# A change to a kernel

A Trainium2 kernel in Tile for eight cores. Each change is traced through the code before it is run; then its result is given, and at the end why.

## The inputs

From the reference program:

~~~python
D_MODEL = 1024
BATCH = 1
SEQ = 512
DEPTH = 2
D_MIX = D_MODEL
GROUP = D_MIX // 4
HEAD_DIM = 64
N_HEADS = GROUP // HEAD_DIM
D_IN = 10 * GROUP
CONV_WIDTH = 31
RET_CHUNK = 128
RET_ROT_THETA = 10000.0
MOBA_BLOCK = 256
MOBA_TOPK = 3
MOBA_QCHUNK = 64
ROPE_THETA = 500000.0
ROT_DIM = HEAD_DIM // 4
POOL_WINDOWS = (2, 4, 8, 16)
POOL_GROUP = GROUP // len(POOL_WINDOWS)
D_FF = -(-8 * D_MODEL // (3 * 256)) * 256
NEG = -1e30
kernel_name = "hybrid_parallel_conv_ret_moba_pool"
_drawn_inputs = setup_float32
def setup_float32(seed: int = 0) -> dict:
    key = jax.random.key(0)
    ks = jax.random.split(key, 24)
    f32 = jnp.float32
    nrm = lambda k, shp, sc: jax.random.normal(k, shp, f32) * sc
    L = DEPTH
    return {
        "x": nrm(ks[0], (BATCH, SEQ, D_MODEL), 1.0),
        "attn_pre_g": 1.0 + nrm(ks[1], (L, D_MODEL), 0.05),
        "w_in": nrm(ks[2], (L, D_MODEL, D_IN), D_MODEL ** -0.5),
        "conv_w": nrm(ks[3], (L, CONV_WIDTH, GROUP), CONV_WIDTH ** -0.5),
        "conv_b": nrm(ks[4], (L, GROUP), 0.02),
        "conv_ln_g": 1.0 + nrm(ks[5], (L, GROUP), 0.05),
        "conv_ln_b": nrm(ks[6], (L, GROUP), 0.02),
        "ret_gn_g": 1.0 + nrm(ks[7], (L, GROUP), 0.05),
        "ret_gn_b": nrm(ks[8], (L, GROUP), 0.02),
        "pool_w": nrm(ks[9], (L, len(POOL_WINDOWS), POOL_GROUP, POOL_GROUP), POOL_GROUP ** -0.5),
        "pool_b": nrm(ks[10], (L, GROUP), 0.02),
        "pool_scale": 1.0 + nrm(ks[11], (L, GROUP), 0.1),
        "w_out": nrm(ks[12], (L, D_MIX, D_MODEL), D_MIX ** -0.5),
        "attn_post_g": 1.0 + nrm(ks[13], (L, D_MODEL), 0.05),
        "ffn_pre_g": 1.0 + nrm(ks[14], (L, D_MODEL), 0.05),
        "w_gate": nrm(ks[15], (L, D_MODEL, D_FF), D_MODEL ** -0.5),
        "w_up": nrm(ks[16], (L, D_MODEL, D_FF), D_MODEL ** -0.5),
        "w_down": nrm(ks[17], (L, D_FF, D_MODEL), D_FF ** -0.5),
        "ffn_post_g": 1.0 + nrm(ks[18], (L, D_MODEL), 0.05),
    }
def setup_float32(seed=0):
    import zlib
    import numpy as np
    out = dict(_drawn_inputs(seed))
    spreads = {}
    factors = {'conv_ln_b': 4.734, 'ret_gn_b': 5.349, 'pool_b': 2.938}
    for name, (base, spread) in spreads.items():
        noise = np.random.default_rng([zlib.crc32(name.encode()), seed]).standard_normal(out[name].shape)
        drawn = base * np.exp(spread * noise) if base else spread * noise
        out[name] = __import__('jax').numpy.asarray(drawn.astype(out[name].dtype))
    for name, factor in factors.items():
        out[name] = (out[name] * factor).astype(out[name].dtype)
    return out
def setup_inputs():
    return {k: jnp.asarray(v).astype(jnp.bfloat16) for k, v in setup_float32(0).items()}
~~~

## The kernel

This version passes the check below.

~~~python
import ml_dtypes
import numpy as np
import concourse.bass as bass
from concourse import mybir
BF = mybir.dt.bfloat16
F32 = mybir.dt.float32
ACT = mybir.ActivationFunctionType
ALU = mybir.AluOpType
GROUPS = [list(range(8))]
AX = ("core_a", "core_b", "hbm")
HX = ("core_b", "hbm")
D = 1024
S = 512
T = 64
L = 2
FF = 352
MT = (128, 128, 96)
HP = (1, 2, 2, 3)
SPLIT = ((0, 5), (5, 8))
PIECES = (3, 2, 2, 1)
P0 = 32
LN_EXP = "natural_log_exp_and_others"
SILU = "silu_and_others"
OFF = {}
_o = 0
for _n, _w in (("rt", 128), ("cos", 512), ("sin", 512), ("dec", 1280), ("a0", 144), ("a1", 144), ("mq", 128),
               ("mt", 128), ("ones_l", 64)):
    OFF[_n] = (_o, _w)
    _o += _w
NB = _o
NF = 6
def input_shard_spec():
    return {
        "x": (None, AX, None),
        "conv_w": (None, None, AX),
        "conv_b": (None, AX),
        "ret_gn_g": (None, HX),
        "ret_gn_b": (None, HX),
        "pool_w": (None, HX, None, None),
        "pool_b": (None, HX),
        "pool_scale": (None, HX),
        "w_gate": (None, None, AX),
        "w_up": (None, None, AX),
        "w_down": (None, AX, None),
    }
def _tables():
    tb = np.zeros((8, 128, NB), np.float32)
    tf = np.zeros((8, 128, NF), np.float32)
    pos = np.arange(S, dtype=np.float64)
    p = np.arange(128)
    for c in range(8):
        ret = c < 4
        h = c % 4
        def put(name, val):
            o, w = OFF[name]
            tb[c, : val.shape[0], o : o + val.shape[1]] = val
        rot, theta = (64, 10000.0) if ret else (16, 500000.0)
        half = rot // 2
        inv = 1.0 / theta ** (np.arange(0, rot, 2) / rot)
        ang = pos[None, :] * inv[:, None]
        cs, sn = np.ones((64, S)), np.zeros((64, S))
        cs[:half] = cs[half:rot] = np.cos(ang)
        sn[:half] = sn[half:rot] = np.sin(ang)
        R = np.zeros((64, 64))
        for i in range(half):
            R[i, i + half] = -1.0
            R[i + half, i] = 1.0
        rt = np.zeros((128, 128))
        rt[:64, :64] = R.T
        rt[64:, 64:] = R.T
        put("rt", rt)
        put("cos", np.concatenate([cs, cs]))
        put("sin", np.concatenate([sn, sn]))
        col = np.arange(S)
        if ret:
            g = 1.0 - 2.0 ** (-5.0 - h)
            diff = col[None, :] - p[:, None]
            d = np.where(diff >= 0, g ** np.maximum(diff, 0) * 0.125, 0.0)
            put("dec", np.concatenate([d, d[:, :384], d[:, :128], d[:, :256]], axis=1))
        else:
            q = np.arange(128)
            put("mq", np.where(q[None, :] > p[:, None], -1e30, 0.0))
            put("mt", np.where(q[None, :] < p[:, None], -1e30, 0.0))
        w = (2, 4, 8, 16)[h]
        t = np.arange(143)
        lag = t[None, :] - p[:, None]
        inw = (lag >= 0) & (lag < w)
        a1 = np.where(inw, 1.0 / w, 0.0) - (lag == 0)
        a0 = np.where(inw, 1.0 / np.minimum(t + 1, w)[None, :], 0.0) - (lag == 0)
        put("a0", a0)
        put("a1", a1)
        ol = np.zeros((128, 64))
        ol[0:64] = 1.0 / 64 if ret else 0.0
        ol[64:128] = 0.0 if ret else 1.0 / 64
        put("ones_l", ol)
        tf[c, :, 0] = 0.0 if ret else 0.125
        tf[c, :, 1] = -30000.0 if ret else 0.0
        tf[c, :, 2] = 0.0 if ret else -1.0
        tf[c, :, 3] = 1.0 if ret else 0.0
        tf[c, :, 4] = 0.0 if ret else 1.0
        tf[c, :, 5] = 1e-5 if ret else 0.0
    return tb.astype(ml_dtypes.bfloat16), tf
def _static():
    t = np.zeros((128, 192), np.float32)
    t[:, 0:128] = np.eye(128)
    sel = np.zeros((31, 4, 8))
    for r in range(4):
        for j in range(8):
            i = 30 - 4 * j - r
            if i >= 0:
                sel[i, r, j] = 0.5
    t[0:31, 128:160] = sel.reshape(31, 32)
    t[:, 160:192] = np.tile(np.eye(32), (4, 1))
    return t.astype(ml_dtypes.bfloat16)
def kernel(tc, ins, outs):
    nc = tc.nc
    out = outs[0]
    tb_np, tf_np = _tables()
    ts = nc.inline_tensor(_static(), name="tab_st")
    tb = nc.inline_tensor(tb_np.reshape(8 * 128, NB), name="tab_bf")
    tf = nc.inline_tensor(tf_np.reshape(8 * 128, NF), name="tab_f32")
    v, a, g, pe = nc.vector, nc.scalar, nc.gpsimd, nc.tensor
    sy = nc.sync
    ET = mybir.EngineType
    with (
        tc.sbuf_pool(name="w", bufs=1) as wp,
        tc.sbuf_pool(name="act", bufs=1) as ap,
        tc.sbuf_pool(name="tmp", bufs=1) as tp,
        tc.sbuf_pool(name="t4", bufs=6) as t4,
        tc.sbuf_pool(name="t2", bufs=14) as t2p,
        tc.psum_pool(name="ps", bufs=8) as pp,
        tc.manual_schedule(engines={ET.Activation, ET.PE, ET.DVE, ET.SP}),
    ):
        def bank(name, dt=F32, shape=(128, 512)):
            return pp.tile(list(shape), dt, name=name, tag="bank")
        st = wp.tile([128, 192], BF, name="st")
        sy.dma_start(out=st[:], in_=ts[:, :])
        pid = sy.partition_id()
        xrow = wp.tile([64, D], BF, name="xrow")
        a.dma_start(out=xrow[:], in_=ins["x"][0])
        vecA = wp.tile([16, 128], BF, name="vecA")
        a.dma_start(out=vecA[:], in_=ins["attn_pre_g"].rearrange("l (k p) -> (l k) p", p=128))
        cwr = wp.tile([31, L, 32], BF, name="cwr")
        a.dma_start(out=cwr[:], in_=ins["conv_w"].rearrange("l w c -> w l c"))
        a.preload_act_table_set(LN_EXP)
        ident = st[:, 0:128]
        cf = wp.tile([128, NF], F32, name="cf")
        sy.dma_start(out=cf[:], in_=tf[bass.ds(pid * 128, 128), :])
        cb = wp.tile([128, NB], BF, name="cb")
        def C(name, rows=128):
            o, w = OFF[name]
            return cb[0:rows, o : o + w]
        def ccol(i, rows=128):
            return cf[0:rows, i : i + 1]
        vec1 = wp.tile([56, 128], BF, name="vec1")
        vec2 = wp.tile([10, 64], BF, name="vec2")
        v.memset(vec2[:], 0.0)
        for i, n in enumerate(("ret_gn_g", "ret_gn_b", "pool_b", "pool_scale")):
            g.dma_start(out=vec2[2 * i : 2 * i + 2, :], in_=ins[n][:, :])
        g.dma_start(out=vec2[8:10, 0:32], in_=ins["conv_b"][:, :])
        wpool = wp.tile([64, L, 64], BF, name="wpool")
        g.dma_start(out=wpool[:], in_=ins["pool_w"].rearrange("l o c d -> (o c) l d"))
        W_in, W_o, W_c, W_g, W_u, W_d = [], [], [], [], [], []
        hbase = sy.snap(pid * 64 + (pid // 4) * 768 + 512)
        cbase = sy.snap(pid * 32)
        for l in range(L):
            W_in.append(wp.tile([128, 8, 320], BF, name=f"win{l}"))
            W_c.append(wp.tile([128, 2, D], BF, name=f"wc{l}"))
            W_o.append(wp.tile([128, 8, D], BF, name=f"wo{l}"))
            W_g.append(wp.tile([128, 8, 2 * FF], BF, name=f"wg{l}"))
            W_d.append(wp.tile([128, 3, D], BF, name=f"wd{l}"))
        def load_in(l, segs=(0, 1, 2, 3), conv=True):
            w = W_in[l]
            src = ins["w_in"][l].rearrange("(k p) c -> p k c", p=128)
            for s_ in segs:
                sy.dma_start(out=w[:, :, 64 * s_ : 64 * s_ + 64], in_=src[:, :, bass.ds(hbase + 256 * s_, 64)])
            for s_ in range(2 if conv else 0):
                sy.dma_start(out=w[:, :, 256 + 32 * s_ : 288 + 32 * s_], in_=src[:, :, bass.ds(cbase + 256 * s_, 32)])
        def load_out(l):
            src = ins["w_out"][l]
            sy.dma_start(out=W_c[l][:], in_=src[0:256, :].rearrange("(s p) d -> p s d", p=128))
            sy.dma_start(out=W_o[l][0:64, :, :], in_=src[256:768, :].rearrange("(s p) d -> p s d", p=64))
            sy.dma_start(out=W_o[l][64:128, 0:4, :], in_=src[768:1024, :].rearrange("(s p) d -> p s d", p=64))
        def load_gate(l):
            sy.dma_start(out=W_g[l][:, :, 0:FF], in_=ins["w_gate"][l].rearrange("(k p) f -> p k f", p=128))
        def load_ffn(l):
            wu = ins["w_up"][l].rearrange("(k p) f -> p k f", p=128)
            sy.dma_start(out=W_g[l][:, :, FF + 32 : 2 * FF], in_=wu[:, :, 0:320])
            sy.dma_start(out=W_g[l][:, :, FF : FF + 32], in_=wu[:, :, 320:FF])
            sy.dma_start(out=W_d[l][:, 0:2, :], in_=ins["w_down"][l, 0:256, :].rearrange("(m p) d -> p m d", p=128))
            sy.dma_start(out=W_d[l][0:96, 2, :], in_=ins["w_down"][l, 256:352, :])
        load_in(0, (0, 1, 3))
        for i, n in enumerate(("attn_post_g", "ffn_pre_g", "ffn_post_g")):
            sy.dma_start(out=vec1[16 * i : 16 * i + 16, :], in_=ins[n].rearrange("l (k p) -> (l k) p", p=128))
        sy.dma_start(out=vec1[48:52, :], in_=ins["conv_ln_g"].rearrange("l (k p) -> (l k) p", p=128))
        sy.dma_start(out=vec1[52:56, :], in_=ins["conv_ln_b"].rearrange("l (k p) -> (l k) p", p=128))
        ones_rms = wp.tile([128, 128], BF, name="ones_rms")
        v.memset(ones_rms[:], 1.0 / D)
        eps6 = wp.tile([128, 1], F32, name="eps6")
        v.memset(eps6[:], 1e-6)
        eps5 = wp.tile([64, 1], F32, name="eps5")
        v.memset(eps5[:], 1e-5)
        zrow = wp.tile([1, 128], BF, name="zrow")
        v.memset(zrow[:], 0.0)
        wrm = wp.tile([128, 512], BF, name="wrm")
        v.memset(wrm[:], 0.0)
        Ka = wp.tile([128, S], BF, name="Ka")
        v.memset(Ka[64:128, :], 0.0)
        Qa = wp.tile([128, S], BF, name="Qa")
        v.memset(Qa[64:128, :], 0.0)
        VE = wp.tile([128, 4, 128], BF, name="VE")
        v.memset(VE[:, :, 64:128], 1.0)
        H4 = wp.tile([128, P0 + S], BF, name="H4")
        v.memset(H4[:, 0 : P0 + 4], 0.0)
        def warm(n):
            wb = bank("wb")
            for _ in range(n):
                pe.matmul(wb[:], ones_rms[:], wrm[:], start=True, stop=True)
        warm(5)
        ptx = bank("ptx", BF, (128, 8, T))
        for k in range(8):
            pe.transpose(ptx[:, k, :], xrow[:, 128 * k : 128 * k + 128], ident[0:64, 0:64])
        x0 = ap.tile([128, 8, T], F32, name="x0")
        pvA = bank("pvA", BF, (128, 16))
        pe.transpose(pvA[:], vecA[:], ident[0:16, 0:16])
        gcolA = wp.tile([128, L, 8], F32, name="gcolA")
        v.tensor_copy(gcolA[:], pvA[:].rearrange("p (l k) -> p l k", l=L))
        warm(3)
        gcol = wp.tile([128, 56], F32, name="gcol")
        vcol = wp.tile([64, 10], F32, name="vcol")
        gnc = wp.tile([64, 4], F32, name="gnc")
        pbs = wp.tile([64, 2], F32, name="pbs")
        cvb = wp.tile([128, 2], F32, name="cvb")
        v.memset(cvb[:], 0.0)
        Wdiag = [wp.tile([128, 8, 32], BF, name=f"wdg{l}") for l in range(L)]
        def setup():
            pv2 = bank("pv2", BF, (64, 10))
            pe.transpose(pv2[:], vec2[:], ident[0:10, 0:10])
            a.activation(vcol[:], pv2[:], ACT.Copy)
            v.tensor_scalar(gnc[:], vcol[:, 0:4], ccol(3, 64), None, op0=ALU.mult)
            v.tensor_tensor(pbs[:], vcol[:, 4:6], vcol[:, 6:8], op=ALU.mult)
            v.tensor_copy(cvb[0:32, :], vcol[0:32, 8:10])
            for l in range(L):
                pw = bank("pw", F32, (128, 8))
                for r in range(4):
                    pe.matmul(pw[32 * r : 32 * r + 32, :], cwr[:, l, :], st[0:31, 128 + 8 * r : 136 + 8 * r],
                              start=True, stop=True)
                wc = tp.tile([128, 8], F32, name=f"wcv{l}")
                a.activation(wc[:], pw[:], ACT.Copy)
                v.tensor_tensor(
                    Wdiag[l][:], st[:, 160:192].unsqueeze(1).to_broadcast([128, 8, 32]),
                    wc[:].unsqueeze(2).to_broadcast([128, 8, 32]), op=ALU.mult)
        def centre(l):
            vs = tp.tile([128, 8], F32, name="vs")
            wv = W_in[l][:, :, 128:192]
            v.reduce_sum(vs[:], wv, axis=mybir.AxisListType.X)
            v.tensor_scalar(vs[:], vs[:], ccol(3), -1.0 / 64, op0=ALU.mult, op1=ALU.mult)
            v.tensor_tensor(wv, wv, vs[:].unsqueeze(2).to_broadcast([128, 8, 64]), op=ALU.add)
        def rstd_of(parts, dt=F32):
            sq = t2p.tile([128, 8, T], BF, name="sq", tag="t2")
            ms = bank("ms", F32, (128, T))
            for src, k0, n in parts:
                a.activation(sq[:, k0 : k0 + n, :], src, ACT.Square)
                for k in range(k0, k0 + n):
                    pe.matmul(ms[:], ones_rms[:], sq[:, k, :], start=(k == 0), stop=(k == 7))
            lg = tp.tile([128, T], F32, name="lg")
            a.activation(lg[:], ms[:], ACT.Ln, bias=eps6[:])
            rs = tp.tile([128, T], dt, name=f"rs{dt}")
            a.activation(rs[:], lg[:], ACT.Exp, scale=-0.5)
            return rs
        def halves(t):
            return [(t[:, lo:hi, :], lo, hi - lo) for lo, hi in SPLIT]
        def gb(which, l, lo=0, n=8):
            ga = gcolA[:, l, :] if which == 0 else gcol[:, 16 * (which - 1) + 8 * l : 16 * (which - 1) + 8 * l + 8]
            return ga[:, lo : lo + n].unsqueeze(2).to_broadcast([128, n, T])
        def gather_h(xt, which, l, nm, nwarm):
            rs = rstd_of(halves(xt))
            warm(nwarm)
            xg = t4.tile([128, 8, T], F32, name="xg", tag="t4")
            v.tensor_tensor(xg[:], xt[:], gb(which, l), op=ALU.mult)
            hs = [ap.tile([128, w_, 8, T], BF, name=f"h{nm}_{i}") for i, w_ in enumerate(HP)]
            mine = [tp.tile([128, w_, T], BF, name=f"hm{i}") for i, w_ in enumerate(HP)]
            with tc.collective(replica_groups=GROUPS, shared_outs=[h[:] for h in hs], sems=4, stream="ag") as cc:
                k0 = 0
                for i, w_ in enumerate(HP):
                    v.tensor_tensor(mine[i][:], xg[:, k0 : k0 + w_, :],
                                    rs[:].unsqueeze(1).to_broadcast([128, w_, T]), op=ALU.mult)
                    k0 += w_
                    inc = cc.remote_dma_broadcast_einops(hs[i][:], mine[i][:], remote_sem=cc.sems[i],
                                                         repeat="R p k t -> S p k R t")
                    cc.wait_inc(cc.sems[i], inc, acquire=[hs[i][:]])
            if l == 0 and which == 0:
                v.tensor_copy(W_in[0][0:1, 0, 128:129], mine[3][0:1, 0, 0:1])
                v.tensor_copy(x0[:], xt[:])
                load_in(0, (2,), False)
                sy.dma_start(out=cb[:], in_=tb[bass.ds(pid * 128, 128), :])
            hk = []
            for i, w_ in enumerate(HP):
                hk += [hs[i][:, j] for j in range(w_)]
            return hs, hk
        def residual(parts, xt, which, l, nm, nwarm, dt=F32):
            zg = t2p.tile([128, 8, T], BF, name="zg", tag="t2")
            rs = rstd_of(parts, BF)
            warm(nwarm)
            for src, k0, n in parts:
                v.tensor_tensor(zg[:, k0 : k0 + n, :], src, gb(which, l, k0, n), op=ALU.mult)
            tt = t2p.tile([128, 8, T], BF, name="tt", tag="t2")
            xn = ap.tile([128, 8, T], dt, name=f"x{nm}{l}")
            for lo, hi in SPLIT:
                v.tensor_tensor(tt[:, lo:hi, :], zg[:, lo:hi, :], rs[:].unsqueeze(1).to_broadcast([128, hi - lo, T]),
                                op=ALU.mult)
            for lo, hi in SPLIT:
                v.tensor_tensor(xn[:, lo:hi, :], xt[:, lo:hi, :], tt[:, lo:hi, :], op=ALU.add)
            return xn
        xt = x0
        for l in range(L):
            hs, hk = gather_h(xt if l else ptx, 0, l, "a", 7 if l else 10)
            if l == 1:
                g.tensor_copy(W_g[1][0:1, 0, 0:1], hs[3][0:1, 0, 0, 0:1])
                load_gate(1)
                load_ffn(1)
            if l == 0:
                setup()
                warm(4)
                centre(0)
                g.tensor_copy(W_c[0][0:1, 0, 0:1], hs[3][0:1, 0, 0, 0:1])
                load_out(0)
            W = W_in[l]
            psC, psA, psV = bank("psC"), bank("psA"), bank("psV", F32, (128, 4, 128))
            for k in range(8):
                pe.matmul(psA[:], W[:, k, 0:128], hk[k], start=(k == 0), stop=(k == 7))
                pe.matmul(psC[:], W[:, k, 192:320], hk[k], start=(k == 0), stop=(k == 7))
            a.preload_act_table_set(SILU)
            th = t4.tile([32, S], F32, name="th", tag="t4")
            a.activation(th[:], psC[96:128, :], ACT.Tanh, scale=0.5)
            X = t2p.tile([128, S], BF, name="X", tag="t2")
            v.tensor_copy(X[:], psA[:])
            t1 = t2p.tile([128, S], BF, name="t1", tag="t2")
            v.tensor_tensor(t1[:], X[:], C("cos"), op=ALU.mult)
            v.scalar_tensor_tensor(H4[0:32, P0 : P0 + S], th[:], 1.0, psC[64:96, :], op0=ALU.add, op1=ALU.mult)
            a.activation(H4[32:64, P0 + 1 : P0 + S], H4[0:32, P0 : P0 + S - 1], ACT.Copy)
            for r in range(2, 4):
                g.tensor_copy(H4[32 * r : 32 * r + 32, P0 + r : P0 + S], H4[0:32, P0 : P0 + S - r])
            s1 = t2p.tile([64, S], BF, name="s1", tag="t2")
            a.activation(s1[:], psC[0:64, :], ACT.Silu)
            def vmm(i):
                for k in range(8):
                    pe.matmul(psV[:, i, :], hk[k][:, 2 * i : 2 * i + 2, :], W[:, k, 128:256],
                              start=(k == 0), stop=(k == 7))
            vmm(0)
            vmm(1)
            psR = bank("psR")
            pe.matmul(psR[:], C("rt"), X[:], start=True, stop=True)
            vmm(2)
            vmm(3)
            if l == 0:
                pv1 = bank("pv1", BF, (128, 56))
                pe.transpose(pv1[:], vec1[:], ident[0:56, 0:56])
            t2 = t2p.tile([128, S], BF, name="t2", tag="t2")
            v.tensor_tensor(t2[:], psR[:], C("sin"), op=ALU.mult)
            v.tensor_tensor(Qa[0:64, :], t1[0:64, :], t2[0:64, :], op=ALU.add)
            v.tensor_tensor(Ka[0:64, :], t1[64:128, :], t2[64:128, :], op=ALU.add)
            U = t2p.tile([128, 4, 64], BF, name="U", tag="t2")
            a.activation(U[:], psV[:, :, 64:128], ACT.Copy)
            a.activation(VE[:, :, 0:64], psV[:, :, 0:64], ACT.Copy)
            if l == 0:
                a.activation(gcol[:], pv1[:], ACT.Copy)
            a.preload_act_table_set(LN_EXP)
            m4 = tp.tile([128, 4], F32, name="m4")
            for i in range(4):
                n = 128 * (i + 1)
                ps = bank("psS")
                pe.matmul(ps[:, 0:n], Qa[:, 128 * i : n], Ka[:, 0:n], start=True, stop=False)
                pe.matmul(ps[:, n - 128 : n], ident, C("mq"), start=False, stop=True)
                v.reduce_max(m4[:, i : i + 1], ps[:, 0:n], axis=mybir.AxisListType.X)
            mb = tp.tile([128, 4, 128], BF, name="mb")
            v.tensor_scalar(mb[:], m4[:].unsqueeze(2).to_broadcast([128, 4, 128]), ccol(2), None, op0=ALU.mult)
            psK = bank("psK")
            for j in range(8):
                c = 32 * (j % 4)
                pe.matmul(psK[c : c + 32, :], Wdiag[l][:, j, :], H4[:, P0 - 4 * j : P0 - 4 * j + S],
                          start=(j < 4), stop=(j >= 4), skip_group_check=True)
            cv = t2p.tile([128, S], BF, name="cv", tag="t2")
            a.activation(cv[:], psK[:], ACT.Identity, bias=cvb[:, l : l + 1])
            psT, E_, R_ = [], [], []
            BL = (((0, 0),), ((1, 0), (3, 384)), ((2, 0),))
            for blocks in BL:
                ps = bank("psT")
                for ib, (j, c0) in enumerate(blocks):
                    pe.matmul(ps[:, c0 : c0 + S - 128 * j], Ka[:, 128 * j : 128 * j + 128], Qa[:, 128 * j : S],
                              start=(ib == 0), stop=False, skip_group_check=True)
                    pe.matmul(ps[:, c0 : c0 + 128], ident, C("mt"), start=False, stop=False, skip_group_check=True)
                psT.append(ps)
                E_.append(t2p.tile([128, S], BF, name="E", tag="t2"))
                R_.append(t2p.tile([128, S], BF, name="Rr", tag="t2"))
            for b, blocks in enumerate(BL):
                for j, c0 in blocks:
                    for i in range(j, 4):
                        cq = c0 + 128 * (i - j)
                        pe.matmul(psT[b][:, cq : cq + 128], mb[:, i, :], ident, start=False, stop=True,
                                  skip_group_check=True)
            psP = bank("psP")
            for j in range(4):
                n = min(143, S - 128 * j)
                pe.matmul(psP[0:64, 128 * j : 128 * j + n], U[:, j, :], C("a0" if j == 0 else "a1")[:, 0:n],
                          start=(j == 0), stop=(j == 3), skip_group_check=True)
            pl = t2p.tile([64, S], BF, name="pl", tag="t2")
            yp = t2p.tile([128, S], BF, name="yp", tag="t2")
            G1 = t2p.tile([64, S], BF, name="G1", tag="t2")
            v.tensor_scalar(G1[:], s1[:], gnc[:, l : l + 1], ccol(4, 64), op0=ALU.mult, op1=ALU.add)
            B1 = t2p.tile([64, S], BF, name="B1", tag="t2")
            v.tensor_scalar(B1[:], s1[:], gnc[:, 2 + l : 3 + l], None, op0=ALU.mult)
            Y = ap.tile([128, 8, T], BF, name="Y")
            CR = ap.tile([128, 8, T], BF, name="CR")
            Yp = ap.tile([128, 8, T], BF, name="Yp")
            with tc.collective(replica_groups=GROUPS, shared_outs=[Y[:], CR[:], Yp[:]], sems=3, stream="a2a") as cc:
                inc = cc.remote_dma_broadcast_einops(
                    CR[:], cv[:].rearrange("p (s t) -> p s t", s=8), remote_sem=cc.sems[0], rearrange="R p S t -> S p R t")
                cc.wait_inc(cc.sems[0], inc, acquire=[CR[:]])
                if l == 0:
                    g.tensor_copy(W_g[0][0:1, 0, 0:1], CR[0:1, 0, 0:1])
                    load_gate(0)
                psO = bank("psO")
                NW = (512, 512, 256)
                def do_e(b):
                    a.activation(E_[b][:, 0 : NW[b]], psT[b][:, 0 : NW[b]], ACT.Exp, scale=ccol(0), bias=ccol(1))
                def do_r(b):
                    v.tensor_tensor(R_[b][:, 0 : NW[b]], psT[b][:, 0 : NW[b]],
                                    C("dec")[:, 512 * b : 512 * b + NW[b]], op=ALU.mult)
                def pv(t, j, c0, first=False, last=False):
                    pe.matmul(psO[:, 128 * j : S], VE[:, j, :], t[:, c0 : c0 + S - 128 * j], start=first, stop=last)
                do_e(0)
                do_r(2)
                do_e(1)
                do_r(0)
                do_e(2)
                do_r(1)
                a.activation(pl[:], psP[0:64, :], ACT.Copy)
                pv(E_[0], 0, 0, first=True)
                pv(R_[2], 2, 0)
                psL = bank("psL", F32, (T, 256))
                for s_ in range(8):
                    pe.matmul(psL[:, 32 * s_ : 32 * s_ + 32], CR[:, s_, :], st[:, 160:192], start=True, stop=True)
                pv(E_[1], 1, 0)
                pv(E_[1], 3, 384)
                pv(R_[0], 0, 0)
                pv(E_[2], 2, 0)
                pv(R_[1], 1, 0)
                pv(R_[1], 3, 384, last=True)
                bst = tp.tile([T, 6], F32, name="bst")
                v.bn_stats(bst[:], psL[:])
                mv = tp.tile([T, 2], F32, name="mv")
                v.bn_aggr(mv[:], bst[:])
                psQ = bank("psQ")
                pe.matmul(psQ[0:64, :], wpool[:, l, :], pl[:], start=True, stop=True)
                warm(1)
                v.tensor_scalar(yp[64:128, :], psQ[0:64, :], vcol[0:64, 4 + l : 5 + l], vcol[0:64, 6 + l : 7 + l],
                                op0=ALU.add, op1=ALU.mult)
                inc = cc.remote_dma_broadcast_einops(
                    Yp[64:128], yp[64:128, :].rearrange("p (s t) -> p s t", s=8), remote_sem=cc.sems[1],
                    rearrange="R p S t -> S p R t")
                cc.wait_inc(cc.sems[1], inc, acquire=[Yp[64:128]])
                sqo = t2p.tile([128, S], BF, name="sqo", tag="t2")
                a.activation(sqo[:], psO[:], ACT.Square)
                l3 = tp.tile([T, 1], F32, name="l3")
                a.activation(l3[:], mv[:, 1:2], ACT.Ln, bias=eps5[:])
                r3 = tp.tile([T, 1], F32, name="r3")
                a.activation(r3[:], l3[:], ACT.Exp, scale=-0.5)
                psW = bank("psW")
                pe.matmul(psW[0:64, :], C("ones_l"), sqo[:], start=True, stop=True)
                warm(4)
                oG = t2p.tile([64, S], BF, name="oG", tag="t2")
                v.tensor_tensor(oG[:], psO[0:64, :], G1[:], op=ALU.mult)
                ln2 = t4.tile([64, S], F32, name="ln2", tag="t4")
                a.activation(ln2[:], psW[0:64, :], ACT.Ln, bias=ccol(5, 64))
                r2 = t2p.tile([64, S], BF, name="r2", tag="t2")
                a.activation(r2[:], ln2[:], ACT.Exp, scale=-0.5)
                xh = t2p.tile([T, 256], BF, name="xh", tag="t2")
                v.tensor_scalar(xh[:], psL[:], mv[:, 0:1], r3[:], op0=ALU.subtract, op1=ALU.mult)
                psY = bank("psY", BF, (128, 2, T))
                for c2 in range(2):
                    pe.transpose(psY[:, c2, :], xh[:, 128 * c2 : 128 * c2 + 128], ident[0:64, 0:64])
                xb = tp.tile([128, 2, T], F32, name="xb")
                cl = tp.tile([128, 2, T], F32, name="cl")
                for c2 in range(2):
                    v.tensor_scalar(xb[:, c2, :], psY[:, c2, :], gcol[:, 48 + 2 * l + c2 : 49 + 2 * l + c2],
                                    gcol[:, 52 + 2 * l + c2 : 53 + 2 * l + c2], op0=ALU.mult, op1=ALU.add)
                v.tensor_scalar(cl[:], xb[:], -40.0, None, op0=ALU.max)
                yr = t2p.tile([64, S], BF, name="yr", tag="t2")
                v.tensor_tensor(yr[:], oG[:], r2[:], op=ALU.mult)
                ya = t2p.tile([64, S], BF, name="ya", tag="t2")
                v.tensor_tensor(ya[:], yr[:], B1[:], op=ALU.add)
                inc = cc.remote_dma_broadcast_einops(
                    Y[0:64], ya[:].rearrange("p (s t) -> p s t", s=8), remote_sem=cc.sems[2], rearrange="R p S t -> S p R t")
                cc.wait_inc(cc.sems[2], inc, acquire=[Y[0:64]])
                g.tensor_copy(Y[64:128, 0:4, :], Yp[64:128, 4:8, :])
                if l == 0:
                    g.tensor_copy(W_g[0][0:1, 0, FF + 32 : FF + 33], Y[0:1, 0, 0:1])
                    load_ffn(0)
            e1 = tp.tile([128, 2, T], F32, name="e1")
            a.activation(e1[:], cl[:], ACT.Exp, scale=-1.0)
            e2 = tp.tile([128, 2, T], F32, name="e2")
            a.activation(e2[:], e1[:], ACT.Ln, bias=1.0)
            e3 = tp.tile([128, 2, T], F32, name="e3")
            a.activation(e3[:], e2[:], ACT.Exp, scale=-1.0)
            yc = tp.tile([128, 2, T], BF, name="yc")
            v.tensor_tensor(yc[:], xb[:], e3[:], op=ALU.mult)
            zs = [bank(f"z{c}", F32, (128, 4, T)) for c in "ab"]
            for z in zs:
                pe.matmul(z[:], zrow[:], C("cos", 1)[:, 0:256].rearrange("p (k t) -> p k t", k=4), start=True, stop=False,
                          skip_group_check=True)
            warm(6)
            def zmm(dt, w_, y_, last=False):
                pe.matmul(zs[dt // 4][:, dt % 4, :], w_[..., 128 * dt : 128 * dt + 128], y_, start=False, stop=last,
                          skip_group_check=True)
            for c2 in range(2):
                for dt in range(8):
                    zmm(dt, W_c[l][:, c2, :], yc[:, c2, :])
            for s_ in range(4):
                for dt in range(8):
                    zmm(dt, W_o[l][:, s_, :], Y[:, s_, :])
            for dt in range(8):
                for s_ in range(4, 8):
                    zmm(dt, W_o[l][0:64, s_, :], Y[0:64, s_, :], last=(s_ == 7))
            xt = residual([(zs[0][:], 0, 4), (zs[1][:], 4, 4)], xt, 1, l, "m", 6)
            hs, hk = gather_h(xt, 2, l, "f", 6)
            a.preload_act_table_set(SILU)
            if l == 0:
                g.tensor_copy(W_in[1][0:1, 0, 128:129], hs[3][0:1, 0, 0, 0:1])
                load_in(1)
                load_out(1)
            fts = [ap.tile([128, S], BF, name=f"ft{m}") for m in range(3)]
            pd0 = []
            order = (0, 2, 1)
            def dmm(pd, dt, m):
                mw = MT[m]
                pe.matmul(pd[:], W_d[l][0:mw, m, 128 * dt : 128 * dt + 128], fts[m][0:mw, :],
                          start=(m == order[0]), stop=(m == order[2]))
            for m in (0, 2, 1):
                pg, pu = bank("pg"), bank("pu")
                if m < 2:
                    for k in range(8):
                        pe.matmul(pg[:], W_g[l][:, k, 128 * m : 128 * m + 128], hk[k], start=(k == 0), stop=(k == 7))
                        pe.matmul(pu[:], W_g[l][:, k, FF + 32 + 128 * m : FF + 160 + 128 * m], hk[k],
                                  start=(k == 0), stop=(k == 7))
                    sg = t4.tile([128, S], F32, name="sg", tag="t4")
                    a.activation(sg[:], pg[:], ACT.Silu)
                    v.tensor_tensor(fts[m][:], sg[:], pu[:], op=ALU.mult)
                    continue
                for k in range(8):
                    pe.matmul(pg[:], W_g[l][:, k, 256 : FF + 32], hk[k], start=(k == 0), stop=(k == 7))
                for k in range(8):
                    c = 64 * (k % 2)
                    pe.matmul(pu[c : c + 64, :], W_g[l][:, k, FF + 288 : 2 * FF], hk[k], start=(k < 2), stop=(k >= 6),
                              skip_group_check=True)
                sg = t4.tile([128, S], F32, name="sg", tag="t4")
                a.activation(sg[0:96, :], pg[0:96, :], ACT.Silu)
                v.tensor_tensor(fts[m][64:96, :], sg[64:96, :], pg[96:128, :], op=ALU.mult)
                ua = t4.tile([64, S], F32, name="ua", tag="t4")
                a.activation(ua[:], pu[64:128, :], ACT.Copy)
                ub = t4.tile([64, S], F32, name="ub", tag="t4")
                v.tensor_tensor(ub[:], ua[:], pu[0:64, :], op=ALU.add)
                v.tensor_tensor(fts[m][0:64, :], sg[0:64, :], ub[:], op=ALU.mult)
                if l == 0:
                    centre(1)
            a.preload_act_table_set(LN_EXP)
            for dt in range(4):
                pd0.append(bank("pd"))
                for m in order[:2]:
                    dmm(pd0[dt], dt, m)
            rr = [ap.tile([128, 8, w_, T], BF, name=f"rr_{i}") for i, w_ in enumerate(PIECES)]
            with tc.collective(replica_groups=GROUPS, shared_outs=[r[:] for r in rr], sems=4, stream="rs") as cc:
                dt = 0
                for i, w_ in enumerate(PIECES):
                    sb = ap.tile([128, 8, w_, T], BF, name=f"sb_{i}")
                    for q in range(w_):
                        if dt < 4:
                            pd = pd0[dt]
                        else:
                            pd = bank("pd")
                            dmm(pd, dt, order[0])
                            dmm(pd, dt, order[1])
                        dmm(pd, dt, order[2])
                        src = pd[:].rearrange("p (s t) -> p s t", s=8)
                        if dt == 7:
                            v.tensor_copy(sb[:, 0:4, q, :], src[:, 0:4, :])
                            a.activation(sb[:, 4:8, q, :], src[:, 4:8, :], ACT.Copy)
                        elif dt % 2 == 0:
                            v.tensor_copy(sb[:, :, q, :], src)
                        else:
                            a.activation(sb[:, :, q, :], src, ACT.Copy)
                        dt += 1
                    inc = cc.remote_dma_broadcast_einops(rr[i][:], sb[:], remote_sem=cc.sems[i],
                                                         rearrange="R p S k t -> S p R k t")
                    cc.wait_inc(cc.sems[i], inc, acquire=[rr[i][:]])
                NA = PIECES[0] + PIECES[1]
                z2 = [(bank("z2a", F32, (128, NA, T)), 0, NA), (bank("z2b", F32, (128, 8 - NA, T)), NA, 8 - NA)]
                dt = 0
                for i, w_ in enumerate(PIECES):
                    t_, k0, _ = z2[i // 2]
                    for s_ in range(8):
                        pe.matmul(t_[:, dt - k0 : dt - k0 + w_, :], ident, rr[i][:, s_, :, :], start=(s_ == 0), stop=(s_ == 7))
                    dt += w_
            z2 = [(t_[:], k0, n) for t_, k0, n in z2]
            xt = residual(z2, xt, 3, l, "o", 6 if l < L - 1 else 0, F32 if l < L - 1 else BF)
        every = [ap.tile([64, 8, 128 * w_], BF, name=f"every{i}") for i, w_ in enumerate(HP)]
        fin = [tp.tile([64, 128 * w_], BF, name=f"fin{i}") for i, w_ in enumerate(HP)]
        with tc.collective(replica_groups=GROUPS, shared_outs=[e[:] for e in every], sems=4, stream="a2a") as cc:
            k0 = 0
            for i, w_ in enumerate(HP):
                pt = bank("pt", BF, (64, 128 * w_))
                for q in range(w_):
                    pe.transpose(pt[:, 128 * q : 128 * q + 128], xt[:, k0 + q, :], ident)
                k0 += w_
                if i % 2 == 0:
                    v.tensor_copy(fin[i][:], pt[:])
                else:
                    a.activation(fin[i][:], pt[:], ACT.Copy)
                inc = cc.remote_dma_broadcast_einops(every[i][:], fin[i][:], remote_sem=cc.sems[i], repeat="R p d -> S p R d")
                cc.wait_inc(cc.sems[i], inc, acquire=[every[i][:]])
        k0 = 0
        for i, w_ in enumerate(HP):
            (sy if i % 2 == 0 else a).dma_start(
                out=out[0][:, 128 * k0 : 128 * (k0 + w_)].rearrange("(r t) d -> t r d", r=8), in_=every[i][:])
            k0 += w_
~~~

## The check

Each version is built for the chip and then run in the instruction-level simulator with its race detector on. The run must end, and the outputs must be finite and agree with the reference within bounds. A version can fail by a data race, a semaphore race, a deadlock, NaN or inf, wrong values, a read of memory that it has not written, or a refusal by the build. The simulator fills memory that was never written with NaN and refuses most reads of bytes that still belong to an earlier tile. Tile gives a tile its slot at its first write; tiles of one tag take their slots in the order in which the code first writes them, while other ready work may be reordered; a deadlock over slots is found when the kernel is built.

## Change 1, to the kernel above

~~~diff
--- before.py
+++ after.py
@@ -267,17 +267,13 @@
             a.activation(lg[:], ms[:], ACT.Ln, bias=eps6[:])
             rs = tp.tile([128, T], dt, name=f"rs{dt}")
             a.activation(rs[:], lg[:], ACT.Exp, scale=-0.5)
-            return rs
+            return rs, ms
         def halves(t):
             return [(t[:, lo:hi, :], lo, hi - lo) for lo, hi in SPLIT]
         def gb(which, l, lo=0, n=8):
             ga = gcolA[:, l, :] if which == 0 else gcol[:, 16 * (which - 1) + 8 * l : 16 * (which - 1) + 8 * l + 8]
             return ga[:, lo : lo + n].unsqueeze(2).to_broadcast([128, n, T])
-        def gather_h(xt, which, l, nm, nwarm):
-            rs = rstd_of(halves(xt))
-            warm(nwarm)
-            xg = t4.tile([128, 8, T], F32, name="xg", tag="t4")
-            v.tensor_tensor(xg[:], xt[:], gb(which, l), op=ALU.mult)
+        def send_h(xg, rs, nm):
             hs = [ap.tile([128, w_, 8, T], BF, name=f"h{nm}_{i}") for i, w_ in enumerate(HP)]
             mine = [tp.tile([128, w_, T], BF, name=f"hm{i}") for i, w_ in enumerate(HP)]
             with tc.collective(replica_groups=GROUPS, shared_outs=[h[:] for h in hs], sems=4, stream="ag") as cc:
@@ -289,18 +285,72 @@
                     inc = cc.remote_dma_broadcast_einops(hs[i][:], mine[i][:], remote_sem=cc.sems[i],
                                                          repeat="R p k t -> S p k R t")
                     cc.wait_inc(cc.sems[i], inc, acquire=[hs[i][:]])
-            if l == 0 and which == 0:
-                v.tensor_copy(W_in[0][0:1, 0, 128:129], mine[3][0:1, 0, 0:1])
-                v.tensor_copy(x0[:], xt[:])
-                load_in(0, (2,), False)
-                sy.dma_start(out=cb[:], in_=tb[bass.ds(pid * 128, 128), :])
             hk = []
             for i, w_ in enumerate(HP):
                 hk += [hs[i][:, j] for j in range(w_)]
-            return hs, hk
+            return hs, hk, mine
+        def prep(x, gb1, gb2):
+            xa = ap.tile([128, 8, T], BF, name="xa")
+            v.scalar_tensor_tensor(xa[:], x, 2.0, gb1, op0=ALU.mult, op1=ALU.mult)
+            xb_ = ap.tile([128, 8, T], BF, name="xb_")
+            v.tensor_tensor(xb_[:], x, gb2, op=ALU.mult)
+            return xa, xb_
+        def gsquare(w1, l1):
+            gq = wp.tile([128, 8, 128], BF, name=f"gq{w1}{l1}")
+            c = 16 * (w1 - 1) + 8 * l1
+            a.activation(gq[:], gcol[:, c : c + 8].unsqueeze(2).to_broadcast([128, 8, 128]), ACT.Square,
+                         scale=1.0 / 32)
+            return gq
+        def fuse(parts, xt, Ae, xab, w1, l1, gq, gg, nm, nwarm):
+            xa, xb_ = xab
+            sz = tp.tile([128, 8, 2, T], BF, name="sz")
+            ms, mc = bank("ms", F32, (128, 2, T)), bank("mc", F32, (128, T))
+            zgg = t2p.tile([128, 8, T], BF, name="zgg", tag="t2")
+            for src, k0, n in parts:
+                a.activation(sz[:, k0 : k0 + n, 0, :], src, ACT.Square)
+                v.tensor_tensor(sz[:, k0 : k0 + n, 1, :], src, xa[:, k0 : k0 + n, :], op=ALU.mult)
+            for src, k0, n in parts:
+                for k in range(k0, k0 + n):
+                    pe.matmul(ms[:], ones_rms[:], sz[:, k], start=(k == 0), stop=(k == 7))
+                for k in range(k0, k0 + n):
+                    pe.matmul(mc[:], gq[:, k, :], sz[:, k, 0, :], start=(k == 0), stop=(k == 7))
+            warm(nwarm)
+            for src, k0, n in parts:
+                v.tensor_tensor(zgg[:, k0 : k0 + n, :], src, gg[:, k0 : k0 + n].unsqueeze(2).to_broadcast([128, n, T]),
+                                op=ALU.mult)
+            def small(n, dt=F32):
+                return tp.tile([128, T], dt, name=n)
+            lg, s_, r_, lq, q_ = small("lg"), small("s_", BF), small("r_"), small("lq"), small("q_", BF)
+            tA, tC, t1, t2, rb = small("tA"), small("tC"), small("t1"), small("t2s"), small("rb", BF)
+            a.activation(lg[:], ms[:, 0, :], ACT.Ln, bias=eps6[:])
+            a.activation(s_[:], lg[:], ACT.Exp, scale=0.5)
+            a.activation(r_[:], lg[:], ACT.Exp, scale=-0.5)
+            v.scalar_tensor_tensor(tA[:], ms[:, 0, :], 1e-6, Ae[:], op0=ALU.add, op1=ALU.mult)
+            v.tensor_tensor(tC[:], tA[:], mc[:], op=ALU.add)
+            v.tensor_tensor(t1[:], ms[:, 1, :], s_[:], op=ALU.mult)
+            v.tensor_tensor(t2[:], t1[:], tC[:], op=ALU.add)
+            a.activation(lq[:], t2[:], ACT.Ln)
+            a.activation(q_[:], lq[:], ACT.Exp, scale=-0.5)
+            ws = t2p.tile([128, 8, T], BF, name="ws", tag="t2")
+            w2 = t2p.tile([128, 8, T], BF, name="w2", tag="t2")
+            v.tensor_tensor(ws[:], xb_[:], s_[:].unsqueeze(1).to_broadcast([128, 8, T]), op=ALU.mult)
+            v.tensor_tensor(w2[:], ws[:], zgg[:], op=ALU.add)
+            hs, hk, _ = send_h(w2, q_, nm)
+            zg = t2p.tile([128, 8, T], BF, name="zg", tag="t2")
+            for src, k0, n in parts:
+                v.tensor_tensor(zg[:, k0 : k0 + n, :], src, gb(w1, l1, k0, n), op=ALU.mult)
+            v.tensor_copy(rb[:], r_[:])
+            tt = t2p.tile([128, 8, T], BF, name="tt", tag="t2")
+            v.tensor_tensor(tt[:], zg[:], rb[:].unsqueeze(1).to_broadcast([128, 8, T]), op=ALU.mult)
+            xn = ap.tile([128, 8, T], F32, name=f"x{nm}{l1}")
+            v.tensor_tensor(xn[:], xt[:], tt[:], op=ALU.add)
+            r2_, An = small("r2_"), tp.tile([128, T], F32, name=f"Ae{nm}")
+            v.tensor_tensor(r2_[:], r_[:], r_[:], op=ALU.mult)
+            v.tensor_tensor(An[:], t2[:], r2_[:], op=ALU.mult)
+            return hs, hk, xn, An
         def residual(parts, xt, which, l, nm, nwarm, dt=F32):
             zg = t2p.tile([128, 8, T], BF, name="zg", tag="t2")
-            rs = rstd_of(parts, BF)
+            rs, _ = rstd_of(parts, BF)
             warm(nwarm)
             for src, k0, n in parts:
                 v.tensor_tensor(zg[:, k0 : k0 + n, :], src, gb(which, l, k0, n), op=ALU.mult)
@@ -314,7 +364,18 @@
             return xn
         xt = x0
         for l in range(L):
-            hs, hk = gather_h(xt if l else ptx, 0, l, "a", 7 if l else 10)
+            if l == 0:
+                rs, ms = rstd_of(halves(ptx))
+                warm(10)
+                xg = t4.tile([128, 8, T], F32, name="xg", tag="t4")
+                v.tensor_tensor(xg[:], ptx[:], gb(0, 0), op=ALU.mult)
+                hs, hk, mine = send_h(xg, rs, "a")
+                v.tensor_copy(W_in[0][0:1, 0, 128:129], mine[3][0:1, 0, 0:1])
+                v.tensor_copy(x0[:], ptx[:])
+                Ae = tp.tile([128, T], F32, name="Ae0")
+                v.tensor_scalar(Ae[:], ms[:], 1e-6, None, op0=ALU.add)
+                load_in(0, (2,), False)
+                sy.dma_start(out=cb[:], in_=tb[bass.ds(pid * 128, 128), :])
             if l == 1:
                 g.tensor_copy(W_g[1][0:1, 0, 0:1], hs[3][0:1, 0, 0, 0:1])
                 load_gate(1)
@@ -322,12 +383,22 @@
             if l == 0:
                 setup()
                 warm(4)
-                centre(0)
                 g.tensor_copy(W_c[0][0:1, 0, 0:1], hs[3][0:1, 0, 0, 0:1])
                 load_out(0)
             W = W_in[l]
             psC, psA, psV = bank("psC"), bank("psA"), bank("psV", F32, (128, 4, 128))
             for k in range(8):
+                if l == 0 and k == 5:
+                    pv1 = bank("pv1", BF, (128, 56))
+                    pe.transpose(pv1[:], vec1[:], ident[0:56, 0:56])
+                    a.activation(gcol[:], pv1[:], ACT.Copy)
+                    gqm, gqf = gsquare(1, 0), None
+                    ggm = wp.tile([128, 16], F32, name="ggm")
+                    v.tensor_tensor(ggm[:], gcol[:, 0:16], gcol[:, 16:32], op=ALU.mult)
+                    ggf = wp.tile([128, 8], F32, name="ggf")
+                    v.tensor_tensor(ggf[:], gcol[:, 32:40], gcolA[:, 1, :], op=ALU.mult)
+                    xab = prep(x0[:], gb(1, 0), gb(2, 0))
+                    centre(0)
                 pe.matmul(psA[:], W[:, k, 0:128], hk[k], start=(k == 0), stop=(k == 7))
                 pe.matmul(psC[:], W[:, k, 192:320], hk[k], start=(k == 0), stop=(k == 7))
             a.preload_act_table_set(SILU)
@@ -353,9 +424,6 @@
             pe.matmul(psR[:], C("rt"), X[:], start=True, stop=True)
             vmm(2)
             vmm(3)
-            if l == 0:
-                pv1 = bank("pv1", BF, (128, 56))
-                pe.transpose(pv1[:], vec1[:], ident[0:56, 0:56])
             t2 = t2p.tile([128, S], BF, name="t2", tag="t2")
             v.tensor_tensor(t2[:], psR[:], C("sin"), op=ALU.mult)
             v.tensor_tensor(Qa[0:64, :], t1[0:64, :], t2[0:64, :], op=ALU.add)
@@ -363,8 +431,6 @@
             U = t2p.tile([128, 4, 64], BF, name="U", tag="t2")
             a.activation(U[:], psV[:, :, 64:128], ACT.Copy)
             a.activation(VE[:, :, 0:64], psV[:, :, 0:64], ACT.Copy)
-            if l == 0:
-                a.activation(gcol[:], pv1[:], ACT.Copy)
             a.preload_act_table_set(LN_EXP)
             m4 = tp.tile([128, 4], F32, name="m4")
             for i in range(4):
@@ -454,16 +520,10 @@
                 psQ = bank("psQ")
                 pe.matmul(psQ[0:64, :], wpool[:, l, :], pl[:], start=True, stop=True)
                 warm(1)
-                v.tensor_scalar(yp[64:128, :], psQ[0:64, :], vcol[0:64, 4 + l : 5 + l], vcol[0:64, 6 + l : 7 + l],
-                                op0=ALU.add, op1=ALU.mult)
-                inc = cc.remote_dma_broadcast_einops(
-                    Yp[64:128], yp[64:128, :].rearrange("p (s t) -> p s t", s=8), remote_sem=cc.sems[1],
-                    rearrange="R p S t -> S p R t")
-                cc.wait_inc(cc.sems[1], inc, acquire=[Yp[64:128]])
+                l3 = tp.tile([T, 1], F32, name="l3")
+                a.activation(l3[:], mv[:, 1:2], ACT.Ln, bias=eps5[:])
                 sqo = t2p.tile([128, S], BF, name="sqo", tag="t2")
                 a.activation(sqo[:], psO[:], ACT.Square)
-                l3 = tp.tile([T, 1], F32, name="l3")
-                a.activation(l3[:], mv[:, 1:2], ACT.Ln, bias=eps5[:])
                 r3 = tp.tile([T, 1], F32, name="r3")
                 a.activation(r3[:], l3[:], ACT.Exp, scale=-0.5)
                 psW = bank("psW")
@@ -477,6 +537,12 @@
                 a.activation(r2[:], ln2[:], ACT.Exp, scale=-0.5)
                 xh = t2p.tile([T, 256], BF, name="xh", tag="t2")
                 v.tensor_scalar(xh[:], psL[:], mv[:, 0:1], r3[:], op0=ALU.subtract, op1=ALU.mult)
+                v.tensor_scalar(yp[64:128, :], psQ[0:64, :], vcol[0:64, 4 + l : 5 + l], vcol[0:64, 6 + l : 7 + l],
+                                op0=ALU.add, op1=ALU.mult)
+                inc = cc.remote_dma_broadcast_einops(
+                    Yp[64:128], yp[64:128, :].rearrange("p (s t) -> p s t", s=8), remote_sem=cc.sems[1],
+                    rearrange="R p S t -> S p R t")
+                cc.wait_inc(cc.sems[1], inc, acquire=[Yp[64:128]])
                 psY = bank("psY", BF, (128, 2, T))
                 for c2 in range(2):
                     pe.transpose(psY[:, c2, :], xh[:, 128 * c2 : 128 * c2 + 128], ident[0:64, 0:64])
@@ -522,9 +588,12 @@
             for dt in range(8):
                 for s_ in range(4, 8):
                     zmm(dt, W_o[l][0:64, s_, :], Y[0:64, s_, :], last=(s_ == 7))
-            xt = residual([(zs[0][:], 0, 4), (zs[1][:], 4, 4)], xt, 1, l, "m", 6)
-            hs, hk = gather_h(xt, 2, l, "f", 6)
+            hs, hk, xt, Ae = fuse([(zs[0][:], 0, 4), (zs[1][:], 4, 4)], xt if l else x0, Ae, xab, 1, l, gqm,
+                                  ggm[:, 8 * l : 8 * l + 8], "f", 10)
             a.preload_act_table_set(SILU)
+            if l == 0:
+                xab = prep(xt[:], gb(3, 0), gb(0, 1))
+                gqf, gqm = gsquare(3, 0), gsquare(1, 1)
             if l == 0:
                 g.tensor_copy(W_in[1][0:1, 0, 128:129], hs[3][0:1, 0, 0, 0:1])
                 load_in(1)
@@ -602,7 +671,11 @@
                         pe.matmul(t_[:, dt - k0 : dt - k0 + w_, :], ident, rr[i][:, s_, :, :], start=(s_ == 0), stop=(s_ == 7))
                     dt += w_
             z2 = [(t_[:], k0, n) for t_, k0, n in z2]
-            xt = residual(z2, xt, 3, l, "o", 6 if l < L - 1 else 0, F32 if l < L - 1 else BF)
+            if l == 0:
+                hs, hk, xt, Ae = fuse(z2, xt, Ae, xab, 3, 0, gqf, ggf, "a", 10)
+                xab = prep(xt[:], gb(1, 1), gb(2, 1))
+            else:
+                xt = residual(z2, xt, 3, l, "o", 0, BF)
         every = [ap.tile([64, 8, 128 * w_], BF, name=f"every{i}") for i, w_ in enumerate(HP)]
         fin = [tp.tile([64, 128 * w_], BF, name=f"fin{i}") for i, w_ in enumerate(HP)]
         with tc.collective(replica_groups=GROUPS, shared_outs=[e[:] for e in every], sems=4, stream="a2a") as cc:
~~~

### Trace

1. Hunks in order.
- `rstd_of` also returns its PSUM tile `ms`.
- `gather_h` becomes `send_h(xg, rs, nm)`, with the same `hs`, `mine`, stream "ag" and four semaphores.
- New `prep` adds `xa` and `xb_` (pool `act`). New `gsquare` adds `gq{w1}{l1}` (pool `w`).
- New `fuse` adds `sz`, `Ae{nm}` and small tiles in `tmp`; `zgg`, `ws`, `w2`, `zg`, `tt` under tag `t2`; banks `ms` and `mc`.
- The loop head at l = 0 is written out and adds `Ae0`.
- `pv1`, `gcol` and `centre(0)` move to k == 5, with `gqm`, `ggm`, `ggf` and `prep`.
- The `yp` write and its broadcast on `cc.sems[1]` move behind `xh`; `l3` moves ahead of `sqo`.
- `fuse` replaces `residual` plus `gather_h` after the mixer, and at the end of l = 0.

2. Is the algebra right? With s² = mean(z²) + 1e-6 and r = 1/s, the new x is x + r·z·g1. Its mean square plus eps, times s², is s²·Ae + s·mean(2·x·g1·z) + mean(z²·g1²).
- `tA` is the first term. `t1` is `ms[:, 1, :]` times `s_`, where `xa` holds 2·x·g1.
- `mc` uses `gq` = (g/32)² = g²/1024, which gives the third term with the 1/D included.
- `w2` = s·x·g2 + z·g1·g2, scaled by `q_` = t2^-1/2. This is h.
- `An` = t2·r², the next Ae.
The formula holds, with bf16 rounding at `s_`, `q_`, `xa`, `xb_`.

3. Are the gains the right ones? Rows of `vec1` are 0:16 attn_post, 16:32 ffn_pre, 32:48 ffn_post. `ggm` is attn_post times ffn_pre, sliced `8 * l`. `ggf` is `gcol[:, 32:40]` times `gcolA[:, 1, :]`. The l = 0 mixer uses `prep(x0[:], gb(1, 0), gb(2, 0))`; the l = 0 FFN uses `gb(3, 0), gb(0, 1)`; the l = 1 mixer uses `gb(1, 1), gb(2, 1)` with `gqm = gsquare(1, 1)`. All agree.

4. Who writes `gcol` before the first read? At k == 5 PE transposes `vec1` into `pv1`, ACT copies it to `gcol`, and `gsquare`, `ggm` and `prep` follow in the code. `x0` is copied from `ptx` in the l = 0 head, before `prep`. `Ae0` reads `ms` before that bank is released. Nothing is read unwritten.

5. Can k == 5 close a cycle? PE trips 0 to 4 need `hk[0..4]` and W columns 0:128 and 192:320. The transpose needs `vec1` and `ident`. DVE in `centre(0)` writes columns 128:192, whose segment load was released by the copy from `mine[3]`. `vmm(0)` reads those columns afterwards in the code. Even if trips 5 to 7 waited for DVE, DVE waits only for ACT's `gcol` and older PE work. There is no cycle. `pv1` has its own bank, so the open groups `psA` and `psC` keep their bits.

6. Are the accumulation groups in `fuse` sound? For parts (0,4),(4,4), `ms` gets k = 0..3, `mc` gets k = 0..3, then both get 4..7; start is at 0 and stop at 7. For z2 the parts are (0,5),(5,3). The Trainium skill's PSUM page has `first_mm` clear bits only in its own 2 KiB bank; `ms` (128 columns) and `mc` (64 columns) are separate bank tiles, so neither clears the other.

7. Bank pressure: two z banks, `ms`, `mc`, `wb` are five of eight. The z banks are freed by DVE's `zg`, which waits for no FFN matmul. In the mixer tail `psO`, `psL`, `psQ`, `wb`, `psW`, `wb`, `psY` make seven at worst. No slot deadlock there.

8. Tag `t2`, 14 slots: X, t1, s1, t2, U, cv, G1, B1, E0, R2, E1, R0, E2, R1 fill 14. `pl` then takes the slot of X, free after `psR`. `sqo`, `oG`, `r2`, `xh`, `yp` follow as t1, t2, U, s1 and the E and R tiles fall free. In `fuse` five are used when most are free.

9. Reuse with bufs=1: `xa` and `xb_` are rewritten by DVE after DVE's own last reads. `Aef` is rewritten at l = 1 after its read in the second `fuse`. `xf0`, `xa0`, `xf1` are distinct names. The moved `yp` broadcast keeps its `wait_inc` on `cc.sems[1]`, between those on 0 and 2; `Yp` is still read after it.

10. Operand legality: `mc` with `tA`, `ms` with `s_`, z with `xa` each have one PSUM input. `scalar_tensor_tensor(tA, ms, …, Ae)` likewise. All start at partition 0.

11. Does SBUF still hold everything? Growth is large: three `gq` of 2048, `sz` 2048, `xa` plus `xb_` 2048, and small tiles. Per partition in bytes, rounded up to 32:
- `w`: the two layers' weights 2 × (5120 + 4096 + 16384 + 11264 + 6144) = 86016; `cb` 6080; `st` 384, `xrow` 2048, `vecA` 256, `cwr` 128, `cf` 32, `vec1` 256, `vec2` 128, `wpool` 256, `ones_rms` 256, eps 64, `zrow` 256, `wrm`, `Ka`, `Qa`, `VE` 4096, `H4` 1088, `gcolA` 64, `gcol` 224, `vcol` 64, `gnc`, `pbs`, `cvb` 96, `Wdiag` 1024. Sum 102816. New: 6144 + 64 + 32, giving 109056.
- `act`: `x0` 2048; ha and hf 16384; Y, CR, Yp 3072; ft 3072; rr 8192; sb 8192; every 16384; `xf0`, `xa0`, `xf1` 6144; `xo1` 1024; `xa`, `xb_` 2048. Sum 66560.
- `tmp`: old tiles 7808 (hm 1024, mb 1024, fin 2048, xb/cl/e1/e2/e3 2560, yc 256, lg and rs 640, the rest 256). New: `sz` 2048, small tiles 2176, three `Ae` 768. Sum 12800.
- `t4`: 6 × 2048 = 12288. `t2`: 14 × 1024 = 14336.
Total: 109056 + 66560 + 12800 + 12288 + 14336 = 215040.

12. What is the limit? The Trainium skill's SBUF page gives 224 KiB active less a 16 KiB descriptor scratch, about 208 KiB = 212992 bytes. The sum exceeds that by 2048. The earlier version summed to 215040 − 6240 − 2048 − 4992 = 201760, which fits. Could names share slots? All `act` and `tmp` tiles in the sum have distinct names; if `xn` tiles shared one slot, the old `residual` would have needed its old x and new x in the same slot, so slots go by name. Whether this builder reserves the full 16 KiB is not printed.

13. Weighing: the arithmetic, banks, ordering and semaphores all close. The space sum does not, by 2048 bytes against the stated usable size, and it would be met first, at allocation on every schedule. The doubt is the exact reserve. The forecast is a refusal for lack of SBUF space.

Verdict before the run: the build refuses it (chance of passing: 36 in 100).

### Result

The version was refused by the build.

~~~text
ValueError: Not enough space for pool "t2" with 14 kb per partition, max_allocated=0 in MemoryType.SB. There was 11.84375 kb per partition left
Pool allocated at kernel.py:157
~~~

## Trying a fix

Steps 11 and 12 found this. The message gives pool "t2" 14 kb wanted and 11.84375 kb left, so 2208 bytes are missing. A repair must free them; tag "t4" can yield two 2048-byte slots, since `gather_h`'s repeated `xg` is gone.

~~~diff
--- before.py
+++ after.py
@@ -127,5 +127,5 @@
         tc.sbuf_pool(name="act", bufs=1) as ap,
         tc.sbuf_pool(name="tmp", bufs=1) as tp,
-        tc.sbuf_pool(name="t4", bufs=6) as t4,
+        tc.sbuf_pool(name="t4", bufs=4) as t4,
         tc.sbuf_pool(name="t2", bufs=14) as t2p,
         tc.psum_pool(name="ps", bufs=8) as pp,
~~~

Dropping two slots of 2048 bytes leaves 16224 bytes before `t2`, which takes 14336 and leaves 1888. The most `t4` tiles needed at once are three: `sg`, `ua` and `ub` of m = 2. Every reuse waits only for readers earlier in the code, so no slot deadlock should arise. What stays untested is what the refusal hid: the fused algebra's bf16 rounding and the new bank order. Both looked sound in the trace, so a pass is likely. Chance of passing: 84 in 100.

The patched version passed the check.

The run confirms that the pools now fit and that four `t4` slots neither deadlock nor break the values; the patched version was not run on a chip. The patch cures the shortage and keeps the whole change. It gives up two slots through which `t4` tiles might overlap. Cutting `t2` from 14 slots to 11 would free 3072 bytes, also enough, but no run tried it.

## Why change 1 failed

A pool must fit in what the pools declared before it leave: the message states it by refusing the last one, and the SBUF page of the Trainium skill gives about 208 KiB usable of 224. Before the change the earlier pools took 13280 bytes less, so the same 14 slots fitted with 11072 bytes to spare.

On a chip. The build refuses this version, so no program exists and nothing reaches a chip.

The trace in hindsight. The step that decided it is 11, with 12 setting its total against the limit.

False: step 5, "DVE waits only for ACT's `gcol` and older PE work". `centre(0)` also reads `W_in[0][:, :, 128:192]`, so it waits for the DMA of `load_in(0, (2,), False)`; there is still no cycle.

Step 12's "exceeds that by 2048" follows from its own sum, but the message makes the shortfall 2208. At a limit of 212992, 200864 bytes were taken before `t2`, against step 11's 200704. The tiles recount as step 11 has them; the other 160 bytes are not printed.

Step 12's doubt about the reserve is settled as to the outcome. The trace named no second fault, and the patched version showed none.

To carry over. When a rewrite adds persistent tiles to a kernel near the SBUF limit, add up every pool in bytes per partition, slots times largest tile for each tag, and compare the sum with the usable size. Leave a margin of a few hundred bytes for what the printed tiles do not account for.
